# A change to a kernel

A Trainium2 kernel in raw Bass. Each change is traced through the code before it is run; then its result is given, and at the end why.

## The inputs

From the reference program:

~~~python
D_MODEL = 1024
BATCH = 1
SEQ = 512
DEPTH = 1
N_META = 16
D_MIX = 2 * D_MODEL
D_SSD = D_MIX // 2
SSD_HEAD_DIM = 64
SSD_HEADS = D_SSD // SSD_HEAD_DIM
SSD_GROUPS = 2
SSD_HEADS_PER_GROUP = SSD_HEADS // SSD_GROUPS
SSD_STATE = 128
SSD_CONV = 4
SSD_CHUNK = 256
D_XBC = D_SSD + 2 * SSD_GROUPS * SSD_STATE
D_S5 = D_MIX - D_SSD
S5_GROUP_WIDTH = 16
S5_GROUPS = D_S5 // S5_GROUP_WIDTH
S5_STATE = 64
D_FF = 4 * D_MODEL
D_IN_PROJ = D_SSD + D_XBC + SSD_HEADS + D_S5
NORM_EPS = 1e-5
DT_MIN = 0.001
DT_MAX = 0.1
_first_inputs = first_inputs
_narrow_inputs = first_inputs
DEPTH_2 = 2
CTX_LEN = 256
GRID_W = 64
CONV_DIM = 512
CONV_K = 31
NA_HEADS = 8
HEAD_DIM = 64
NA_DIM = NA_HEADS * HEAD_DIM
NA_KH_MAX = 8
NA_KW = 16
ROPE_THETA = 10000.0
FFN_DIM = 2816
FFN_CONV_K = 3
N_BRANCH = 2
EPS = 1e-6
GLU_END = 2 * CONV_DIM
QKV_END = GLU_END + 3 * NA_DIM
IN_DIM = QKV_END + N_BRANCH * D_MODEL
_drawn_inputs = setup_inputs
def setup_inputs(seed=0):
    out = dict(first_inputs(seed))
    for name, value in second_inputs(seed + 1).items():
        if name != "x":
            out[name + "_2"] = value
    return out
def setup_inputs(seed=0):
    import zlib
    import numpy as np
    out = dict(_drawn_inputs(seed))
    spreads = {}
    factors = {'lam_re': 6.675,
     'ctx_2': 2.748,
     'norm1_g_2': 8.0,
     'conv_dw_b_2': 8.0,
     'conv_ln_g_2': 8.0,
     'conv_ln_b_2': 8.0,
     'na_rpb_2': 8.0,
     'norm2_g_2': 6.392,
     'ffn_dw_b_2': 6.896,
     'final_norm_g_2': 2.837}
    for name, (base, spread) in spreads.items():
        noise = np.random.default_rng([zlib.crc32(name.encode()), seed]).standard_normal(out[name].shape)
        drawn = base * np.exp(spread * noise) if base else spread * noise
        out[name] = jnp.asarray(drawn.astype(out[name].dtype))
    for name, factor in factors.items():
        out[name] = (out[name] * factor).astype(out[name].dtype)
    return out
~~~

## The kernel

This version passes the check below. Parts that the changes do not touch are left out, as marked.

~~~python
import math
import numpy as np
import concourse.bass as bass
import concourse.mybir as mybir
from concourse.alu_op_type import AluOpType as ALU
F32 = mybir.dt.float32
F32R = mybir.dt.float32r
ACT = mybir.ActivationFunctionType
AX = mybir.AxisListType
P = 128
DM = 1024
NT = DM // P
# ... lines 13 to 21 left out
LB = 8
# ... lines 23 to 29 left out
NH, DH = 8, 64
FF2_TILES = 22
CHUNKS2 = [(0, 8), (8, 8), (16, 6)]
GW, GH = 64, 8
NEG = -1e30
ROUND = 12582912.0
TWO_PI_HI, TWO_PI_LO = 6.28125, 2 * math.pi - 6.28125
R = 4
CREDIT = 4
# ... lines 39 to 44 stand in the diff
MIX = {2: (4, 0), 3: (5, 1)}
VEC = {}
def vec_layout():
    at = 0
    for name, n in ([("g_mix", 8), ("cw0", 12), ("cw1", 12), ("cw2", 12), ("cw3", 12), ("cb", 12),
                     ("dtb", 1), ("alog", 1), ("dskip", 8), ("g_ssd", 8), ("b_glu", 16), ("g_s5", 8),
                     ("g_mlp", 8), ("g_final", 8), ("gf2", 8), ("c", 16), ("eps5", 1), ("eps6", 1), ("halfpi", 1), ("one", 1)]
                    + [(f"{n}{l}", k) for l in range(2) for n, k in
                       (("bada", 48), ("n1", 8), ("n2", 8), ("dw", 4 * KTAP), ("dwb", 4), ("lng", 4), ("lnb", 4),
# ... lines 54 to 60 left out
class Steps:
    def __init__(self, sem, names, first=0):
        self.sem, self.names, self.n = sem, names, len(names)
        self.first, self.taken = first, 0
    def part(self, passes):
# ... lines 66 to 70 left out
    def past(self, step, i=0, back=0):
        return (i + (self.first + CREDIT - back)) * self.n + self.names.index(step) + 1
def build(nc, A, out):
    base, K = 16640, 1024
    def at(name, shape, offset, dt=F32):
        assert base + offset + int(np.prod(shape[1:])) * 4 <= 229368, name
        return nc.alloc_sbuf_tensor_at(name, shape, dt, offset=base + offset, align_bytes=4)
    def sem(name):
        return nc.alloc_semaphore(name)
    def steps(name, *names):
        s = Steps(sem(name), names)
        every_steps.append(s)
        return s
    every_steps = []
    wraw = at("wraw", [P, R, 8, P], 0)
    whi = at("whi", [P, R, 8, P], 16 * K, F32R)
    wlo = at("wlo", [P, R, 8, P], 32 * K, F32R)
    O_H, O_HC, O_X = 48 * K, 64 * K, 72 * K
    res = at("res", [P, NT, SEQ], O_H)
    resc = at("resc", [P, NT, CTX], O_HC)
# ... lines 91 to 94 left out
    O_HL = O_HH + 16 * K
    hhi = at("hhi", [P, NT, SEQ], O_HH, F32R)
    hlo = at("hlo", [P, NT, SEQ], O_HL, F32R)
    O_C = O_HL + 16 * K
# ... lines 99 to 101 left out
    O_M = O_V + NVEC * 4
    mod = at("mod", [P, 2, 48, 2], O_M)
    cs = at("cs", [P, 8, 2], O_M + 768)
    gm = at("gm", [P, 2, 2, 8, 2], O_M + 832)
    O_KC = O_M + 832 + 256
    kctx = at("kctx", [P, 4, CTX], O_KC)
    vctx = at("vctx", [P, 2, CONV], O_KC + 4 * K)
    SC = O_KC + 8 * K
    ps = nc.alloc_psum_tensor("ps", [P, 8, 512], F32)
# ... lines 111 to 118 left out
    def col(name, k=0):
        return vec[:, bass.ds(VEC[name][0] + k, 1)]
    def colr(name, n, k=0):
        return vec[:, VEC[name][0] + k:VEC[name][0] + k + n]
    landed = [sem(f"w_landed{s}") for s in range(R)]
    hi_done = [sem(f"w_hi{s}") for s in range(R)]
    lo_done = [sem(f"w_lo{s}") for s in range(R)]
    unit_done = [sem(f"unit_done{s}") for s in range(R)]
    acc_free = [sem(f"acc_free{s}") for s in range(R)]
    s_in = sem("inputs_landed")
    s_cst = sem("const_landed")
# ... lines 130 to 135 stand in the diff
        else:
            with eng.Fori(0, n) as i:
                body(i)
    def acc(s, T):
        return ps[:, 2 * s, 0:T] if T <= 512 else ps[:, 2 * s:2 * s + 2, 0:HALF]
    def flat(ap, T):
        return ap if T <= 512 else ap.rearrange("p (a b) -> p a b", a=2)
    def split_hi(act, g, i=0, rb=0):
# ... lines 144 to 150 stand in the diff
        if g >= N_UNITS:
            return
        s, rnd = slot(g, i, rb)
        pool.wait_ge(hi_done[s], rnd + 1)
        pool.tensor_tensor(wlo[:, s], wraw[:, s], whi[:, s].bitcast(F32), ALU.subtract).then_inc(lo_done[s], 1)
    def pool_units(pool, U, n, per=4):
        def body(i):
            for j in range(per):
                split_lo(pool, U + j + R, i, per // R)
        loop(pool, n, body)
    def act_units(act, U, n, per=4):
        def body(i):
            for j in range(per):
                split_hi(act, U + j + R, i, per // R)
# ... lines 165 to 171 stand in the diff
        for kt in range(nk):
            if ready is not None:
                ready(kt)
            first, end = kt == 0, kt == nk - 1
            if dual:
                parts = [(s + R * (kt // 4), 0, T)]
                first, end = kt % 4 == 0, kt % 4 == 3
            for bank, a, b in parts:
                o = ps[:, bank, 0:b - a]
# ... lines 181 to 183 left out
        last.then_inc(unit_done[s], 1)
    def read_out(g, i=0, rb=0, back=0):
        return slot(g, i, rb)[1] + 2 - back
    def all_freed(eng, U):
        for s in range(R):
            eng.wait_ge(acc_free[s], (U - 1 - s) // R + 2 if U > s else 1)
    NS = SC + 32 * K
# ... lines 191 to 194 left out
    n_sq, n_acc, n_sum, n_root, n_t, n_hi, n_lo, n_fin = (
        steps("norm_square", "sq"), steps("norm_squares_added", "acc"), steps("norm_sum", "sum"),
        steps("norm_root", "root"), steps("norm_scaled", "t"), steps("norm_hi", "hi"),
        steps("norm_lo", "lo"), steps("norm_in_place", "fin"))
    def norm_act(act, n, src, T, eps, ready=None, split=True, shift=None, dst=None):
        for kt in range(NT):
# ... lines 201 to 224 left out
        for kt in range(NT):
# ... lines 226 to 246 left out
        for kt in range(NT):
# ... lines 248 to 268 left out
    uT = at("uT", [P, NT, TM], SC)
    xbc = at("xbc", [P, XBC_TILES, NCH * CHUNK], SC + 4 * NT * TM)
# ... lines 271 to 277 left out
    s_conv = steps("conv", "conv")
    s_cz = sem("conv_pads_zero")
    s_dta, s_dtd = steps("dt_scalar", "exp", "ln"), steps("dt_vector", "absneg", "dt")
    s_xbc = steps("xbc_ready", "x")
    def proj_pe(pe):
# ... lines 283 to 285 left out
        for kt in range(NT):
# ... lines 287 to 290 left out
        loop_u(U_Z, 2, SEQ, N_META)
    def proj_act(act):
        def u_body(i):
            for j in range(4):
                s, rnd = slot(U_U + j, i, 1)
                act.wait_ge(unit_done[s], rnd + 2)
# ... lines 297 to 299 left out
        s, rnd = slot(U_DT)
        act.wait_ge(unit_done[s], rnd + 2)
# ... lines 302 to 309 left out
        def x_body(i):
            for j in range(4):
                m = i * 4 + j
                s, rnd = slot(U_XBC + j, i, 1)
                act.wait_ge(unit_done[s], rnd + 2)
# ... lines 315 to 320 left out
        def z_body(i):
            for j in range(4):
                s, rnd = slot(U_Z + j, i, 1)
                act.wait_ge(unit_done[s], rnd + 2)
                act.activation(zs[:, i * 4 + j], acc(s, SEQ), ACT.Silu).then_inc(acc_free[s], 1)
                split_hi(act, U_Z + j + R, i, 1)
        loop(act, 2, z_body)
    def proj_dve(dve):
# ... lines 329 to 343 left out
        def body(i):
            for j in range(4):
                m = i * 4 + j
                dve.wait_ge(acc_free[(U_XBC + j) % R], read_out(U_XBC + j, i, 1))
                dve.wait_ge(s_xbc.sem, s_xbc.past("x", m, 2))
                o = cac[:, j % 2]
                dve.tensor_scalar(o, cin[:, j % 2, 0:TM], col("cw0", m), col("cb", m), ALU.mult, ALU.add)
                for k in range(1, 4):
                    dve.drain()
                    ins = dve.scalar_tensor_tensor(o, cin[:, j % 2, k:k + TM], col(f"cw{k}", m), o, ALU.mult, ALU.add)
# ... lines 354 to 380 stand in the diff
                g = colr(f"n{k + 1}{l}", 8).unsqueeze(2).to_broadcast([P, 8, 2])
                dve.tensor_scalar(gm[:, l, k], mod[:, l, off:off + 8], 1.0, None, ALU.add)
                dve.drain()
                ins = dve.tensor_tensor(gm[:, l, k], gm[:, l, k], g, ALU.mult)
        ins.then_inc(s_ad, 1)
    Y = at("Y", [P, NT, NCH * CHUNK], O_HC)
    XS = O_X + 12288
    xc = at("xc", [P, XBC_TILES, CHUNK], XS)
    xdt = at("xdt", [P, 16, HEAD], XS + 6144)
    xe = at("xe", [P, 16, HEAD], XS + 10240)
    btok = at("btok", [P, 2, STATE], XS + 14336)
    cbm = at("cbm", [P, 2, CHUNK], XS + 15360)
    st = at("st", [P, 16, HEAD], XS + 16384)
    wd = at("wd", [P, 16, CHUNK], O_H)
    ce = at("ce", [P, 16, CHUNK], O_H + 8 * K)
    eb = at("eb", [P, 16, CHUNK], O_HH)
    d_v = steps("ssd_vector", "xc", "bt", "xdt", "dl", "xe", "wm", "yo", "state")
    d_p = steps("ssd_tensor", "xt", "bt", "bc", "y", "st")
    d_a = steps("ssd_scalar", "e", "w", "dte")
# ... lines 400 to 405 stand in the diff
            for m in range(8):
                last = pe.transpose(ps[:, m // 4, (m % 4) * P:(m % 4 + 1) * P], xc[:, m], ident)
            last.then_inc(d_p.sem, 1)
            for g in range(2):
                pe.transpose(ps[:, 2, g * P:(g + 1) * P], xc[:, 8 + g], ident)
            for k in range(2):
                pe.transpose(ps[:, 2, 256 + 16 * k:272 + 16 * k], ads[:, k], ident[0:16, 0:16])
            for g in range(2):
                last = pe.matmul(ps[:, 3, g * P:(g + 1) * P], xc[:, 8 + g], xc[:, 10 + g], start=True, stop=True)
            last.then_inc(d_p.sem, 1)
            for h in range(16):
                last = pe.matmul(bc[:, h], ident[0:16, h:h + 1].to_broadcast([16, P]), ads[:, 0], start=True, stop=True)
            last.then_inc(d_p.sem, 1)
            pe.wait_ge(d_v.sem, d_v.past("wm", c))
            pe.wait_ge(d_g.sem, d_g.past("ce", c))
            for h in range(16):
                o = ps[64 * (h % 2):64 * (h % 2) + 64, h // 8, (h // 2 % 4) * P:(h // 2 % 4 + 1) * P]
                pe.matmul(o, xdt[:, h], wd[:, h], start=True, stop=False)
                last = pe.matmul(o, st[:, h], ce[:, h], start=False, stop=True)
            last.then_inc(d_p.sem, 1)
            for g in range(2):
                last = pe.matmul(ps[:, 2 + g], btok[:, g], xe[:, 8 * g:8 * g + 8].rearrange("p a b -> p (a b)"),
                                 start=True, stop=True)
            last.then_inc(d_p.sem, 1)
        loop(pe, NCH, body)
    def ssd_act(act):
        def body(c):
            act.wait_ge(d_p.sem, d_p.past("bc", c))
            act.wait_ge(d_v.sem, d_v.past("state", c, 1))
            act.activation(eb[:, :], bc, ACT.Exp).then_inc(d_a.sem, 1)
            act.wait_ge(d_v.sem, d_v.past("dl", c))
            act.activation(wd[:, :], wd[:, :], ACT.Exp).then_inc(d_a.sem, 1)
            act.activation(dte[:, :], dte[:, :], ACT.Exp).then_inc(d_a.sem, 1)
        loop(act, NCH, body)
    def ssd_pool(pool):
        def body(c):
            pool.wait_ge(d_a.sem, d_a.past("e", c))
            pool.wait_ge(d_v.sem, d_v.past("xc", c))
            pool.wait_ge(d_p.sem, d_p.past("y", c, 1))
            for g in range(2):
                h = slice(8 * g, 8 * g + 8)
                ins = pool.tensor_tensor(ce[:, h], eb[:, h], xc[:, 10 + g].unsqueeze(1).to_broadcast([P, 8, CHUNK]), ALU.mult)
# ... lines 448 to 453 stand in the diff
            t = bass.ds(c * CHUNK, CHUNK)
            dve.wait_ge(d_p.sem, d_p.past("y", c, 1))
            dve.wait_ge(d_g.sem, d_g.past("ce", c, 1))
            dve.tensor_copy(ads[:, :], ad[:, :, t])
            dve.tensor_copy(xc[:, :], xbc[:, :, t]).then_inc(d_v.sem, 1)
            dve.drain()
            dve.wait_ge(d_p.sem, d_p.past("bt", c))
            dve.wait_ge(d_p.sem, d_p.past("st", c, 1))
# ... lines 462 to 491 left out
        all_freed(dve, U_OUT1)
        dve.tensor_tensor(Y[:, :, CHUNK:], Y[:, :, CHUNK:], zs[:, :], ALU.mult).then_inc(s_yg.sem, 1)
        dve.drain()
    s_yg = steps("ssd_gated", "gated")
# ... lines 496 to 501 left out
    def add_dve(dve, U, n, dst, T, gate=None):
        def body(i):
            for j in range(4):
                s, rnd = slot(U + j, i, 1)
                dve.wait_ge(unit_done[s], rnd + 2)
                m = i * 4 + j
                d = dst[:, m, 0:T]
                if gate is None:
                    ins = dve.tensor_tensor(d, d, ps[:, s, 0:T], ALU.add)
                else:
                    ins = dve.scalar_tensor_tensor(d, ps[:, s, 0:T], gate(m), d, ALU.mult, ALU.add)
                ins.then_inc(acc_free[s], 1)
        loop(dve, n, body)
        dve.drain()
    Z1, Z2, ZB = O_HC, SC + 4 * NT * TM, O_KC
# ... lines 517 to 533 left out
    ka = at("ka", [16, 8, LB, 16], Z2 + 20320)
# ... lines 535 to 541 left out
    e_pa, e_pv = steps("s5_param_scalar", "step", "mag", "sin"), steps("s5_param_vector", "ls", "angle", "done")
    f_v = steps("s5_vector", "ba", "u2s", "ka", "rot", "sp", "y2s", "lo")
    f_p = steps("s5_tensor", "u2", "bat", "k", "u3", "w", "y", "yt")
    f_a = steps("s5_scalar", "us", "bat", "u3", "g", "hi")
# ... lines 546 to 571 left out
    def s5_param_dve(dve):
        dve.wait_ge(s_5in, 48)
        s, rnd = slot(U_OUT1 + 7)
        dve.wait_ge(unit_done[s], rnd + 2)
# ... lines 576 to 640 left out
    def s5_dve(dve):
        def body(i):
            pr = bass.ds(i * 4, 4)
# ... lines 644 to 665 left out
            ins.then_inc(f_v.sem, 1)
            dve.drain()
            dve.wait_ge(f_p.sem, f_p.past("u2", i))
            dve.tensor_copy(u2[0:NB].rearrange("p g k h -> p k g h"),
                                    ps[0:NB, 4:6].rearrange("p a (k g h) -> p (a k) g h", k=4, g=8)).then_inc(f_v.sem, 1)
            dve.wait_ge(f_p.sem, f_p.past("k", i))
            dve.wait_ge(f_d, (i + 1) * 128)
            dve.tensor_tensor(dd[:, :], ident[0:16, 0:16].unsqueeze(1).to_broadcast([16, 8, 16]),
                              d5[:, bass.ds(i * 8, 8)].unsqueeze(2).to_broadcast([16, 8, 16]), ALU.mult)
            dve.tensor_copy(ka[:, :], ps[0:16, 2:4].rearrange("p a (g k h) -> p (a g) k h", g=4, k=8))
            dve.drain()
            dve.tensor_tensor(ka[:, :, 0], ka[:, :, 0], dd[:, :], ALU.add).then_inc(f_v.sem, 1)
# ... lines 678 to 687 left out
            dve.tensor_tensor(td, wr, ei, ALU.mult).then_inc(f_v.sem, 1)
# ... lines 689 to 698 left out
            dve.tensor_tensor(tc, sv[:, 0], ei, ALU.mult)
            dve.tensor_tensor(td, sv[:, 1], er, ALU.mult)
            dve.drain()
            n = NB - 1
            dve.tensor_tensor(spv[:, 0, :, 1:], ta[:, :, 0:n], tb[:, :, 0:n], ALU.subtract)
            dve.tensor_tensor(spv[:, 1, :, 1:], tc[:, :, 0:n], td[:, :, 0:n], ALU.add).then_inc(f_v.sem, 1)
            dve.drain()
            dve.wait_ge(f_p.sem, f_p.past("y", i))
            dve.tensor_copy(y2[0:NB].rearrange("p k g h -> p g k h"),
# ... lines 708 to 713 stand in the diff
        pe.wait_ge(s_m0, 1)
        all_freed(pe, U_GLU)
        def body(i):
            pe.wait_ge(f_a.sem, f_a.past("us", i))
            pe.wait_ge(f_v.sem, f_v.past("rot", i, 1))
            for k in range(LB):
                kk = LB - 1 - k
                last = pe.transpose(ps[0:NB, 4 + kk // 4, (kk % 4) * P:(kk % 4 + 1) * P], us[:, k::LB], ident)
            last.then_inc(f_p.sem, 1)
            pe.wait_ge(f_v.sem, f_v.past("ba", i))
# ... lines 724 to 728 left out
            pe.wait_ge(f_v.sem, f_v.past("ka", i, 1))
# ... lines 730 to 735 left out
            pe.wait_ge(f_v.sem, f_v.past("u2s", i))
            pe.wait_ge(f_v.sem, f_v.past("y2s", i, 1))
            for g in range(8):
                last = pe.transpose(ps[:, 6 + g // 4, (g % 4) * NB:(g % 4 + 1) * NB],
                                    u2[0:NB, g].rearrange("p k h -> p (k h)"), ident[0:NB, 0:NB])
            last.then_inc(f_p.sem, 1)
            pe.wait_ge(f_a.sem, f_a.past("u3", i))
            for p in range(4):
                for r in range(2):
                    for g in range(2):
# ... lines 746 to 751 stand in the diff
                o = ps[0:NB, 6 + p // 2, (p % 2) * 256:(p % 2 + 1) * 256]
                for r in range(2):
                    pe.matmul(o, spv[:, r, p], cab[:, r, p, :, 1:9].rearrange("p g k h -> p g (k h)"), start=r == 0, stop=False)
# ... lines 755 to 765 stand in the diff
        def body(i):
            act.wait_ge(f_p.sem, f_p.past("u2", i, 1))
            act.activation(us[:, :], uT[:, i], ACT.Copy).then_inc(f_a.sem, 1)
            act.wait_ge(f_p.sem, f_p.past("bat", i))
            act.activation(bat[:, :], ps[:, 0:2].rearrange("p r (q m) -> p r q m", q=4), ACT.Copy).then_inc(f_a.sem, 1)
            act.wait_ge(f_p.sem, f_p.past("u3", i))
            act.wait_ge(f_p.sem, f_p.past("y", i, 1))
            act.activation(u3[:, :].rearrange("p (a g) c -> p a (g c)", a=2),
                                   ps[:, 6:8, 0:4 * NB], ACT.Copy).then_inc(f_a.sem, 1)
            act.wait_ge(f_v.sem, f_v.past("ka", i))
            act.wait_ge(f_p.sem, f_p.past("y", i, 1))
            for k in range(LB):
                r0 = 16 * (LB - 1 - k)
                act.dma_start(mt[r0:r0 + 16, :, 16 * k:], ka[:, :, 0:LB - k].rearrange("p g k h -> p g (k h)")).then_inc(f_d, 16)
            act.wait_ge(f_p.sem, f_p.past("yt", i))
            act.wait_ge(f_v.sem, f_v.past("lo", i, 1))
            for b in range(2):
                ins = act.activation(yg[:, :].rearrange("p (c k) -> p k c", k=LB)[:, 4 * b:4 * b + 4],
                                     ps[:, b, 0:4 * NB].rearrange("p (k c) -> p k c", k=4)[:, :, NB0:], ACT.Gelu)
            ins.then_inc(f_a.sem, 1)
            act.drain()
            act.activation(hhi[:, i], yg[:, :], ACT.Copy).then_inc(f_a.sem, 1)
        loop(act, NT, body)
    def s5_ready(pe):
        return lambda kt: pe.wait_ge(f_v.sem, f_v.past("lo", kt))
    sgl = at("sgl", [P, 2, SEQ], SC + 16 * K)
    s5o = at("s5o", [P, NT, SEQ], SC)
    def pairs_pe(pe, U, n, xh, xl, T):
        loop(pe, n, lambda i: [pe_unit(pe, U + j, i, 1, xh, xl, T) for j in range(4)])
    def glu_act(act):
        act.wait_ge(f_v.sem, f_v.past("lo", NT - 1))
        def body(i):
            for j in range(2):
                split_hi(act, U_GLU + 2 * j + R, i, 1)
                s, rnd = slot(U_GLU + 2 * j + 1, i, 1)
                act.wait_ge(unit_done[s], rnd + 2)
                act.wait_ge(acc_free[(U_GLU + 2 * j) % R], read_out(U_GLU + 2 * j, i, 1, 1))
                act.activation(sgl[:, j], ps[:, s, :], ACT.Sigmoid, bias=col("b_glu", i * 2 + j + 8)).then_inc(acc_free[s], 1)
                split_hi(act, U_GLU + 2 * j + 1 + R, i, 1)
        loop(act, 4, body)
    def glu_dve(dve):
        def body(i):
            for j in range(2):
                s, rnd = slot(U_GLU + 2 * j, i, 1)
                dve.wait_ge(unit_done[s], rnd + 2)
                dve.wait_ge(acc_free[(U_GLU + 2 * j + 1) % R], read_out(U_GLU + 2 * j + 1, i, 1))
                ins = dve.scalar_tensor_tensor(s5o[:, i * 2 + j], ps[:, s, :], col("b_glu", i * 2 + j), sgl[:, j], ALU.add, ALU.mult)
                ins.then_inc(acc_free[s], 1)
            dve.drain()
        loop(dve, 4, body)
    rl = at("rl", [P, 2, SEQ], SC)
    m_v, m_h, m_l = steps("mlp_square", "v"), steps("mlp_hi", "hi"), steps("mlp_lo", "lo")
    rv = at("rv", [P, 2, SEQ], SC + 4 * K)
# ... lines 819 to 827 left out
        for kt in range(NT):
            normed("mlp")(pe)(kt)
        loop(pe, 4, chunk)
    def mlp_act(act):
        act.wait_ge(n_hi.sem, n_hi.past("hi", hi_before[NORM["mlp"]] + NT - 1))
        def chunk(c):
            for m in range(8):
                s, rnd = slot(U_FF + m, c, 4)
                act.wait_ge(unit_done[s], rnd + 2)
# ... lines 837 to 845 left out
    def mlp_dve(dve):
        def chunk(c):
# ... lines 848 to 855 left out
            for m in range(8):
                s, rnd = slot(U_FF + 8 + m, c, 4)
                dve.wait_ge(unit_done[s], rnd + 2)
# ... lines 859 to 862 left out
    qT = at("qT", [P, 4, SEQ], SC)
    kT = at("kT", [P, 4, 6 * P], SC + 8 * K)
    vT = at("vT", [P, 6, CONV], SC + 20 * K)
    pex = at("pex", [P, 2, SEQ], O_HH)
    pT = at("pT", [P, 2, SEQ], O_HH + 4 * K)
    osb = at("osb", [P, 4, CONV], SC + 40 * K + 768)
    sm = at("sm", [P, 3, 2], SC + 48 * K + 768)
    biasb = at("biasb", [P, 2, 4, 2 * P], O_HH + 8 * K)
    qst = at("qst", [P, SEQ], O_HL + 8 * K)
    kst = at("kst", [P, 6 * P], O_HL + 10 * K)
    kcs = at("kcs", [P, CTX], O_HL + 13 * K)
    raw = at("raw", [P, 2, SEQ], O_HL + 8 * K)
    rt = at("rt", [P, 2, SEQ], O_HL + 12 * K)
    vraw = at("vraw", [P, 2, SEQ], O_HH + 8 * K)
    ub = at("ub", [P, 4, SEQ + 2 * PADT], SC + 32 * K)
    co = at("co", [P, 4, SEQ], O_HH)
    cn = at("cn", [P, 4, SEQ], SC + 32 * K)
    gs = at("gs", [P, 2, SEQ], O_HH + 8 * K)
    mhi = at("mhi", [P, NT, SEQ], SC, F32R)
    mlo = at("mlo", [P, NT, SEQ], SC + 16 * K, F32R)
    gt = at("gt", [P, 2 * NT, SEQ], SC)
    mv = at("mv", [P, 2, SEQ], SC + 40 * K)
    fa = at("fa", [P, 2, 2, SEQ], SC)
    fs = at("fs", [P, 2, 2, SEQ], SC + 8 * K)
    lsq = at("lsq", [P, 4, SEQ], SC + 40 * K)
    lmu = at("lmu", [P, SEQ], O_HL)
    lrs = at("lrs", [P, SEQ], O_HL + 2 * K)
    s_bias = sem("attn_bias_landed")
    shared = {}
    U_KV = N_B1 + 2 * N_LAYER
    class Pass:
        def __init__(self, key, layer, lat, U):
# ... lines 895 to 900 left out
            def s(name, *names, passes):
                if name not in shared:
                    shared[name] = steps(name, *names)
                return shared[name].part(passes if full or name[:3] in ("qk_", "v_r", "v_t", "v_d") else 0)
# ... lines 905 to 917 left out
            self.f_a, self.f_v, self.f_h = (s("ffn_a", "a", "g", passes=22), s("ffn_v", "h", "lo", passes=22),
# ... lines 919 to 921 left out
        def gain(self, k):
            return lambda kt: gm[:, self.l, k, kt, self.ci:self.ci + 1]
        def modv(self, part):
            return lambda kt: mod[:, self.l, bass.ds(part * 8 + kt, 1), self.ci]
# ... lines 926 to 933 left out
        for kt in range(NT):
# ... lines 935 to 961 left out
    def inproj_act(act, p, glu=True):
        T = p.T
        if glu:
            def gb(i):
                for j in range(2):
                    m = i * 2 + j
                    split_hi(act, p.U + 2 * j + R, i, 1)
                    s, rnd = slot(p.U + 2 * j + 1, i, 1)
                    act.wait_ge(unit_done[s], rnd + 2)
# ... lines 971 to 974 left out
            def qb(i):
                for j in range(4):
                    s, rnd = slot(p.U + 8 + j, i, 1)
                    act.wait_ge(unit_done[s], rnd + 2)
# ... lines 979 to 985 left out
        else:
            for j in range(4):
                s, rnd = slot(p.U + j)
                act.wait_ge(unit_done[s], rnd + 2)
# ... lines 990 to 995 left out
        for j in range(4):
            s, rnd = slot(Uv + j)
            act.wait_ge(unit_done[s], rnd + 2)
# ... lines 999 to 1004 left out
    def inproj_dve(dve, p, glu=True):
        T = p.T
        if glu:
            dve.memset(ub[:, :, 0:PADT], 0.0)
            dve.memset(ub[:, :, PADT + T:2 * PADT + T], 0.0)
            def gb(i):
                for j in range(2):
                    m = i * 2 + j
                    s, rnd = slot(p.U + 2 * j, i, 1)
                    dve.wait_ge(unit_done[s], rnd + 2)
# ... lines 1015 to 1018 left out
        if p.lat:
            for part, dst in ((0, qT), (1, kT)):
                def qb(j2, part=part, dst=dst):
                    for jj in range(2):
                        j = j2 * 2 + jj
                        m = part * 4 + j
# ... lines 1025 to 1028 left out
                        if part == 0:
# ... lines 1030 to 1063 left out
    def conv_dve(dve, p):
# ... lines 1065 to 1068 left out
        def tap(k):
            for m in range(4):
                o = co[:, m, 0:T]
                dve.scalar_tensor_tensor(o, ub[:, m, bass.ds(k + 1, T)], col(f"dw{l}", k * 4 + 4 + m), o, ALU.mult, ALU.add)
# ... lines 1073 to 1081 left out
        ins = dve.tensor_tensor(cn_(p), co[:, :, 0:T], ps[:, 7, 0:T].unsqueeze(1).to_broadcast([P, 4, T]), ALU.subtract)
# ... lines 1083 to 1120 left out
    def attn_pe(pe, p):
        nj, W, nb = attn(p)
        n = 2 * nj
        all_freed(pe, p.U + 20)
        def body(hp):
# ... lines 1126 to 1144 left out
            def values(u):
# ... lines 1146 to 1148 left out
                for b in range(nb):
                    c = bass.ds(hp * P + 64 * h, 64)
# ... lines 1151 to 1172 left out
    def attn_act(act, p):
# ... lines 1174 to 1176 left out
        def body(hp):
            if p.lat:
                act.wait_ge(p.a_max.sem, p.a_max.past("max", hp * n, 1))
                act.dma_start(biasb[:, :], A["attn_bias"][p.l, hp]).then_inc(s_bias, 16)
            def exps(u):
                act.wait_ge(p.a_max.sem, p.a_max.past("max", hp * n + u))
                act.wait_ge(p.a_out.sem, p.a_out.past("out", hp * n + u, 2))
                act.activation(pex[:, u % 2, 0:W], ps[:, 4 + u % 2, 0:W], ACT.Exp, bias=sm[:, 0, u % 2:u % 2 + 1],
                               accum_out=sm[:, 1, u % 2:u % 2 + 1]).then_inc(p.a_exp.sem, 1)
            exps(0)
            for u in range(n):
                if u + 1 < n:
                    exps(u + 1)
                act.wait_ge(p.a_turn.sem, p.a_turn.past("turned", hp * n + u))
                act.wait_ge(p.a_pv.sem, p.a_pv.past("values", hp * n + u, 2))
                act.activation(pT[:, u % 2, 0:W], ps[:, 6 + u % 2, 0:W], ACT.Copy).then_inc(p.a_pt.sem, 1)
# ... lines 1193 to 1198 left out
    def attn_dve(dve, p):
        nj, W, nb = attn(p)
        n = 2 * nj
        def body(hp):
# ... lines 1203 to 1218 left out
            def outp(u):
# ... lines 1220 to 1224 left out
                dve.tensor_scalar(osb[:, j, bass.ds(hp * P + 64 * h, 64)], ps[:, u % 2, 0:64],
# ... lines 1226 to 1244 left out
    def gates_act(act, p):
        def body(i):
            for j in range(4):
                s, rnd = slot(p.U + 20 + j, i, 1)
                act.wait_ge(unit_done[s], rnd + 2)
                act.activation(gt[:, i * 4 + j, 0:p.T], ps[:, s, 0:p.T], ACT.Sigmoid).then_inc(acc_free[s], 1)
                split_hi(act, p.U + 20 + j + R, i, 1)
# ... lines 1252 to 1256 left out
        def body(i):
            for j in range(4):
                m = i * 4 + j
                split_hi(act, p.U + 36 + j + R, i, 1)
                act.wait_ge(p.m_v.sem, p.m_v.past("v", m))
                act.activation(mhi[:, m, 0:p.T], mv[:, j % 2, 0:p.T], ACT.Copy).then_inc(p.m_h.sem, 1)
        loop(act, 2, body)
    def merge_dve(dve, p):
        T = p.T
        all_freed(dve, p.U + 36)
        def body(i):
            for j in range(4):
                m = i * 4 + j
                s, rnd = slot(p.U + 36 + j, i, 1)
                dve.wait_ge(unit_done[s], rnd + 2)
                gc, ga = gt[:, m, 0:T], gt[:, m + NT, 0:T]
                dve.tensor_tensor(gc, ps[:, s, 0:T], gc, ALU.mult)
                dve.tensor_tensor(ga, ps[:, s + R, 0:T], ga, ALU.mult).then_inc(acc_free[s], 1)
                dve.drain()
                v = mv[:, j % 2, 0:T]
                dve.tensor_tensor(v, gc, ga, ALU.add).then_inc(p.m_v.sem, 1)
                dve.wait_ge(p.m_h.sem, p.m_h.past("hi", m))
                dve.tensor_tensor(mlo[:, m, 0:T], v, mhi[:, m, 0:T].bitcast(F32), ALU.subtract).then_inc(p.m_v.sem, 1)
        loop(dve, 2, body)
    def ffn_units(p):
        U = p.U + 52
# ... lines 1283 to 1285 left out
    def ffn_pe(pe, p):
        n1 = p.norm(1)
        for kt in range(NT):
            pe.wait_ge(n_lo.sem, n_lo.past("lo", hi_before[n1] + kt))
        for U, D, t0, n in ffn_units(p):
            loop(pe, n // 2, lambda i: [pe_unit(pe, U + j, i, 1, xhi, xlo, p.T) for j in range(4)])
            for kt in range(n):
                pe.wait_ge(p.f_v.sem, p.f_v.past("lo", t0 + kt))
            loop(pe, 2, lambda i: [pe_unit(pe, D + j, i, 1, hhi, hlo, p.T, n) for j in range(4)])
    def ffn_act(act, p):
        T, l = p.T, p.l
        for U, D, t0, n in ffn_units(p):
            def body(i):
                for j in range(2):
                    t = i * 2 + (t0 + j)
                    for k, name in enumerate("ag"):
                        s, rnd = slot(U + 2 * j + k, i, 1)
                        act.wait_ge(unit_done[s], rnd + 2)
                        act.wait_ge(p.f_v.sem, p.f_v.past("h", t, 2))
                        act.activation(fa[:, j, k, 0:T], ps[:, s, 0:T], ACT.Identity,
                                                 scale=col(f"fw1{l}", t + 22 * k), bias=col(f"fb{l}", t + 22 * k)).then_inc(p.f_a.sem, 1)
                        split_hi(act, U + 2 * j + k + R, i, 1)
                    act.wait_ge(acc_free[(U + 2 * j + 1) % R], read_out(U + 2 * j + 1, i, 1))
                    act.activation(fs[:, j, 0, 0:T], fa[:, j, 1, 0:T], ACT.Silu).then_inc(p.f_h.sem, 1)
                    act.wait_ge(p.f_v.sem, p.f_v.past("h", t))
                    act.activation(hhi[:, i * 2 + j, 0:T], fs[:, j, 1, 0:T], ACT.Copy).then_inc(p.f_h.sem, 1)
            loop(act, n // 2, body)
            act_units(act, D, 2)
    def ffn_dve(dve, p, last=False):
        T, l = p.T, p.l
        for U, D, t0, n in ffn_units(p):
            def body(i):
                for j in range(2):
                    t = i * 2 + (t0 + j)
                    for k, name in enumerate("ag"):
                        s = slot(U + 2 * j + k)[0]
                        dve.wait_ge(p.f_a.sem, p.f_a.past(name, t))
                        o = fa[:, j, k]
                        dve.scalar_tensor_tensor(o[:, 1:T], ps[:, s, 0:T - 1], col(f"fw0{l}", t + 22 * k), o[:, 1:T], ALU.mult, ALU.add)
                        dve.drain()
                        ins = dve.scalar_tensor_tensor(o[:, 0:T - 1], ps[:, s, 1:T], col(f"fw2{l}", t + 22 * k), o[:, 0:T - 1], ALU.mult, ALU.add)
                        ins.then_inc(acc_free[s], 1)
                    dve.wait_ge(p.f_h.sem, p.f_h.past("silu", t))
                    dve.tensor_tensor(fs[:, j, 1, 0:T], fs[:, j, 0, 0:T], fa[:, j, 0, 0:T], ALU.mult).then_inc(p.f_v.sem, 1)
                    dve.wait_ge(p.f_h.sem, p.f_h.past("hi", t))
                    h = i * 2 + j
                    dve.tensor_tensor(hlo[:, h, 0:T], fs[:, j, 1, 0:T], hhi[:, h, 0:T].bitcast(F32), ALU.subtract).then_inc(p.f_v.sem, 1)
            loop(dve, n // 2, body)
            add_dve(dve, D, 2, p.res, T, gate=p.modv(5))
    passes = [Pass("c0", 0, False, N_B1), Pass("l0", 0, True, N_B1 + N_LAYER),
              Pass("c1", 1, False, U_KV), Pass("l1", 1, True, U_KV + 8)]
    assert N_UNITS == U_KV + 8 + N_LAYER
    added = {"c0b": N_B1 + 44, "c1a": N_B1 + N_LAYER - 8, "l0b": N_B1 + N_LAYER + 44,
# ... lines 1339 to 1361 left out
    with nc.Block() as setup:
        @setup.gpsimd
        def _(pool):
            for s in every_steps:
                s.credit(pool)
            for s in range(R):
                pool.nop().then_inc(unit_done[s], 1)
                pool.nop().then_inc(acc_free[s], 1)
            pool.nop().then_inc(f_d, 128)
    with nc.Block() as block:
        @block.sync
        def _(sp):
            sp.dma_start(xin[:, :], A["x0T"]).then_inc(s_in, 16)
# ... lines 1375 to 1383 stand in the diff
                for j in range(n - n % R, n):
# ... lines 1385 to 1399 stand in the diff
            segment(U_KV + 8, N_B1 + N_LAYER, N_LAYER)
            sp.wait_ge(n_fin.sem, n_fin.past("fin", 2 * NT - 1))
            sp.dma_start(out, res[:, :]).then_inc(s_out, 16)
            sp.wait_ge(s_out, 16)
        @block.tensor
        def _(pe):
# ... lines 1406 to 1412 stand in the diff
            add_pe(pe, U_OUT1, 2, hhi, hlo, SEQ, ready=normed("ssd")(pe))
            s5_pe(pe)
            for kt in range(NT):
                pe.wait_ge(f_v.sem, f_v.past("lo", kt))
            pairs_pe(pe, U_GLU, 4, hhi, hlo, SEQ)
            norm_pe(pe, NORM["s5"], SEQ)
            add_pe(pe, U_OUT2, 2, xhi, xlo, SEQ, ready=normed("s5")(pe))
            norm_pe(pe, NORM["mlp"], SEQ)
            mlp_pe(pe)
            norm_pe(pe, NORM["final1"], SEQ)
            for p in passes:
                full = p.key != "c1"
                norm_all("pe", p, 0)(pe)
                inproj_pe(pe, p, full)
                if full:
# ... lines 1428 to 1436 left out
        def _(act):
            act.wait_ge(s_cst, 32)
            act.activation(cs[:, :], colr("c", 16).rearrange("p (k c) -> p k c", c=2), ACT.Silu).then_inc(s_cs, 1)
# ... lines 1440 to 1447 left out
            act.dma_start(res[:, :], A["x0T"][:, :, N_META:]).then_inc(s_x, 16)
            norm_act(act, NORM["ssd"], ysrc, SEQ, "eps5", ready=lambda e, kt: e.wait_ge(s_yg.sem, s_yg.past("gated")), dst=(hhi, hlo))
            act.wait_ge(n_lo.sem, n_lo.past("lo", 2 * NT - 1))
            act.dma_start(pm[:, 0:3], A["s5_lam"]).then_inc(s_5in, 16)
            act.dma_start(bc5[:, :], A["s5_bc"]).then_inc(s_5in, 16)
            act.dma_start(d5[:, :], A["s5_d"]).then_inc(s_5in, 16)
            act_units(act, U_OUT1, 2)
# ... lines 1455 to 1457 left out
            norm_act(act, NORM["s5"], lambda kt: s5o[:, kt], SEQ, "eps5", ready=lambda e, kt: e.wait_ge(acc_free[(U_GLU + 2 * kt) % R], read_out(U_GLU + 2 * kt)))
# ... lines 1459 to 1461 left out
            norm_act(act, NORM["final1"], rsrc, SEQ, "eps5", ready=lambda e, kt: e.wait_ge(acc_free[(N_B1 - 8 + kt) % R], read_out(N_B1 - 8 + kt)), split=False)
            act.dma_start(resc[:, :], A["ctxT"]).then_inc(s_c, 16)
# ... lines 1464 to 1471 left out
                    merge_act(act, p)
                    act_units(act, p.U + 44, 2)
                    norm_all("act", p, 1)(act)
                    ffn_act(act, p)
            norm_act(act, NORM["final2"], rsrc, SEQ, "eps6", ready=lambda e, kt: e.wait_ge(acc_free[(N_UNITS - 8 + kt) % R], read_out(N_UNITS - 8 + kt)), split=False)
        @block.vector
        def _(dve):
            dve.wait_ge(s_cst, 32)
# ... lines 1480 to 1492 stand in the diff
            norm_dve(dve, NORM["mlp"], rsrc, SEQ, g1("g_mlp"))
            mlp_dve(dve)
            norm_dve(dve, NORM["final1"], rsrc, SEQ, g1("g_final"), split=False)
            dve.drain()
            for p in passes:
                full = p.key != "c1"
                norm_all("dve", p, 0)(dve)
                inproj_dve(dve, p, full)
# ... lines 1501 to 1505 left out
                    norm_all("dve", p, 1)(dve)
                    ffn_dve(dve, p)
            norm_dve(dve, NORM["final2"], rsrc, SEQ, g1("gf2"), split=False)
        @block.gpsimd
        def _(pool):
            for g in range(R):
                split_lo(pool, g)
            pool_units(pool, U_U, 2)
# ... lines 1514 to 1520 stand in the diff
    c[:, CONST["ident"]:][:, :P] = np.eye(P)
    c[:, CONST["ones"]:][:, :P] = 1 / DM
    c[:, CONST["ones512"]:][:, :P] = 1 / CONV
    c[:, CONST["tri"]:][:, :P] = i[:, None] <= i[None, :]
    r = np.zeros((P, P))
    for m in range(P):
        if m % 32 < 16:
            r[m + 16, m] = -1
# ... lines 1529 to 1543 left out
def unit_stream(a):
# ... lines 1545 to 1553 left out
    for part in (w[:, o_dt + 16:], dt, w[:, DM:o_dt], w[:, :DM]):
        for u in tiles(part):
# ... lines 1556 to 1570 left out
    assert len(units) == N_B1
# ... lines 1572 to 1643 left out
def arrays_of(a):
# ... lines 1645 to 1651 left out
    out = {
        "x0T": fm(h0), "ctxT": fm(a["ctx_2"][0]), "vecs": packed_vectors(a), "consts": consts(),
        "stream": unit_stream(a), "w_ada": np.concatenate([tiles(a["w_ada_2"][l]) for l in range(2)]),
# ... lines 1655 to 1657 left out
def kernel(**inputs):
# ... lines 1659 to 1662 left out
    A = {k: nc.dram_tensor(k, v.shape, F32, kind="ExternalInput").ap() for k, v in arrays.items()}
    out = nc.dram_tensor("outT", (P, NT, SEQ), F32, kind="ExternalOutput").ap()
    build(nc, A, out)
# ... lines 1666 to 1668 left out
~~~

## The check

Each version is built for the chip and then run in the instruction-level simulator with its race detector on. The run must end, and the outputs must be finite and agree with the reference within bounds. A version can fail by a data race, a semaphore race, a deadlock, NaN or inf, wrong values, a read of memory that it has not written, or a refusal by the build. The simulator fills memory that was never written with NaN and refuses most reads of bytes that still belong to an earlier tile.

## Change 1, to the kernel above

~~~diff
--- before.py
+++ after.py
@@ -39,6 +39,8 @@
 U_U, U_DT, U_XBC, U_Z = 0, 8, 9, 21
 U_OUT1, U_GLU, U_OUT2, U_FF = 29, 37, 53, 61
 N_B1 = U_FF + 4 * 16
+N_ADA = 2 * 48
+U_ADA = U_GLU + R
 N_LAYER = 20 + 24 + 8 + 16 + 8 + 16 + 8 + 12 + 8
 N_UNITS = N_B1 + 3 * N_LAYER + 8
 WIN_AT = [0, 1, 3, 4]
@@ -130,6 +132,8 @@
     s_out = sem("out_landed")
     def slot(g, i=0, rb=0):
         return g % R, g // R + i * rb
+    def raw_round(g, i=0, rb=0):
+        return slot(g, i, rb)[1] + (N_ADA // R if g >= U_ADA else 0)
     def loop(eng, n, body):
         if n == 1:
             body(0)
@@ -144,7 +148,7 @@
         if g >= N_UNITS:
             return
         s, rnd = slot(g, i, rb)
-        act.wait_ge(landed[s], (rnd + 1) * 16)
+        act.wait_ge(landed[s], (raw_round(g, i, rb) + 1) * 16)
         act.wait_ge(unit_done[s], rnd + 1)
         act.activation(whi[:, s], wraw[:, s], ACT.Copy).then_inc(hi_done[s], 1)
     def split_lo(pool, g, i=0, rb=0):
@@ -165,7 +169,7 @@
         loop(act, min(n, (N_UNITS - R - U) // per), body)
     def pe_unit(pe, g, i, rb, xh, xl, T, nk=8, ready=None, dual=False, wide=False, c0=0):
         s, rnd = slot(g, i, rb)
-        pe.wait_ge(lo_done[s], rnd + 1)
+        pe.wait_ge(lo_done[s], raw_round(g if g < U_GLU else g + R, i, rb) + (1 if g < U_GLU else 0))
         pe.wait_ge(acc_free[s], rnd + 1)
         parts = [(s, 0, T)] if not wide else [(2 * s, 0, T)] if T <= 512 else [(2 * s, 0, HALF), (2 * s + 1, HALF, TM)]
         last = None
@@ -354,27 +358,19 @@
                 ins.then_inc(s_conv.sem, 1)
                 dve.drain()
         loop(dve, 3, body)
-    AW = SC + 16 * K
-    s_al = [sem(f"ada_landed{s}") for s in range(4)]
-    s_ap, s_ad, s_cs = steps("ada_products", "m"), sem("ada_done"), sem("silu_c")
-    araw = at("araw", [P, 4, 8, P], O_HC)
-    def ada_pe(pe):
-        pe.wait_ge(s_cs, 1)
-        all_freed(pe, U_OUT1)
-        def body(i):
-            for s in range(4):
-                pe.wait_ge(s_al[s], (i + 1) * 16)
-                o = ps[:, 7, bass.ds((i * 4 + s) * 2, 2)]
-                for kt in range(8):
-                    last = pe.matmul(o, araw[:, s, kt], cs[:, kt], start=kt == 0, stop=kt == 7)
-                last.then_inc(s_ap.sem, 1)
-        loop(pe, 24, body)
+    s_ad, s_cs = sem("ada_done"), sem("silu_c")
+    def ada_pe(pe, i, part):
+        for j in range(R):
+            g = U_ADA + 4 * part + j
+            s, rnd = slot(g, i, 3)
+            pe.wait_ge(landed[s], (rnd + 1) * 16)
+            for kt in range(8):
+                last = pe.matmul(ps[:, 3, 8 * part + 2 * j:8 * part + 2 * j + 2], wraw[:, s, kt], cs[:, kt], start=kt == 0, stop=kt == 7)
+            last.then_inc(lo_done[s], 1)
     def ada_dve(dve):
-        dve.wait_ge(s_ap.sem, s_ap.past("m", 95))
-        v = ps[:, 7, 0:192].rearrange("p (l m c) -> p l m c", l=2, c=2)
         for l in range(2):
             b = colr(f"bada{l}", 48).unsqueeze(2).to_broadcast([P, 48, 2])
-            dve.tensor_tensor(mod[:, l], v[:, l], b, ALU.add)
+            dve.tensor_tensor(mod[:, l], mod[:, l], b, ALU.add)
         dve.drain()
         for l in range(2):
             for k, off in ((0, 8), (1, 32)):
@@ -400,6 +396,7 @@
     d_g = steps("ssd_gpsimd", "ce")
     bc = ps[:, 4:8].rearrange("p a (h l) -> p (a h) l", h=4)
     def ssd_pe(pe):
+        all_freed(pe, U_OUT1)
         def body(c):
             pe.wait_ge(d_v.sem, d_v.past("xc", c))
             pe.wait_ge(d_v.sem, d_v.past("state", c, 1))
@@ -448,6 +445,8 @@
             ins.then_inc(d_g.sem, 1)
         loop(pool, NCH, body)
     def ssd_dve(dve):
+        s, rnd = slot(U_Z + 7)
+        dve.wait_ge(unit_done[s], rnd + 2)
         dve.memset(st[:, :], 0.0)
         dve.wait_ge(s_xbc.sem, s_xbc.past("x", XBC_TILES - 1))
         def body(c):
@@ -708,6 +707,9 @@
                                     ps[0:NB, 6:8].rearrange("p a (g k h) -> p (a g) k h", g=4, k=8)).then_inc(f_v.sem, 1)
             dve.wait_ge(f_a.sem, f_a.past("hi", i))
             dve.tensor_tensor(hlo[:, i], yg[:, :], hhi[:, i].bitcast(F32), ALU.subtract).then_inc(f_v.sem, 1)
+            s, rnd = slot(U_ADA + 11, i, 3)
+            dve.wait_ge(lo_done[s], rnd + 1)
+            dve.tensor_copy(mod[:, :].rearrange("p l m c -> p (l m c)")[:, bass.ds(i * 24, 24)], ps[:, 3, 0:24])
             dve.drain()
         loop(dve, NT, body)
     def s5_pe(pe):
@@ -746,6 +748,8 @@
                         last = pe.matmul(ps[64 * g:64 * g + 64, 4 + r, p * NB:(p + 1) * NB],
                                          bat[:, r, p, 64 * g:64 * g + 64], u3[:, 2 * p + g], start=True, stop=True)
             last.then_inc(f_p.sem, 1)
+            pe.wait_ge(f_v.sem, f_v.past("ka", i))
+            ada_pe(pe, i, 0)
             pe.wait_ge(f_v.sem, f_v.past("sp", i))
             pe.wait_ge(f_d, (i + 2) * 128)
             for p in range(4):
@@ -755,11 +759,13 @@
                 for g in range(2):
                     last = pe.matmul(o[:, g * P:(g + 1) * P], u3[:, 2 * p + g], mt[:, 2 * p + g], start=False, stop=g == 1)
             last.then_inc(f_p.sem, 1)
+            ada_pe(pe, i, 1)
             pe.wait_ge(f_v.sem, f_v.past("y2s", i))
             for k in range(LB):
                 last = pe.transpose(ps[:, k // 4, (k % 4) * NB:(k % 4 + 1) * NB],
                                     y2[0:NB, k].rearrange("p g h -> p (g h)"), ident[0:NB, 0:NB])
             last.then_inc(f_p.sem, 1)
+            ada_pe(pe, i, 2)
         loop(pe, NT, body)
     def s5_act(act):
         act.wait_ge(s_m0, 1)
@@ -1375,9 +1381,9 @@
             sp.dma_start(vec[:, :], A["vecs"]).then_inc(s_cst, 16)
             sp.dma_start(cst[:, :], A["consts"]).then_inc(s_cst, 16)
             def load(g, row, i=0, rb=0):
-                s, rnd = slot(g, i, rb)
+                s = g % R
                 if g >= R:
-                    sp.wait_ge(lo_done[s], rnd)
+                    sp.wait_ge(lo_done[s], raw_round(g, i, rb))
                 sp.dma_start(wraw[:, s], A["stream"][row]).then_inc(landed[s], 16)
             def segment(g, row, n):
                 loop(sp, n // R, lambda i: [load(g + j, i * R + (row + j), i, 1) for j in range(R)])
@@ -1385,15 +1391,14 @@
                     load(g + j, row + j)
             for g in range(R):
                 load(g, g)
-            segment(R, R, U_OUT1)
-            s, rnd = slot(U_Z + 7)
-            sp.wait_ge(unit_done[s], rnd + 2)
+            segment(R, R, U_ADA - R)
             def ada(i):
-                for s in range(4):
-                    sp.wait_ge(s_ap.sem, s_ap.past("m", i * 4 + s, 4))
-                    sp.dma_start(araw[:, s], A["w_ada"][i * 4 + s]).then_inc(s_al[s], 16)
-            loop(sp, 24, ada)
-            segment(U_OUT1 + R, U_OUT1 + R, N_B1 - U_OUT1 - R)
+                for j in range(R):
+                    s, rnd = slot(U_ADA + j, i, 1)
+                    sp.wait_ge(lo_done[s], rnd)
+                    sp.dma_start(wraw[:, s], A["w_ada"][i * R + j]).then_inc(landed[s], 16)
+            loop(sp, N_ADA // R, ada)
+            segment(U_ADA, U_ADA, N_B1 - U_ADA)
             segment(N_B1, N_B1, N_LAYER)
             segment(N_B1 + N_LAYER, N_B1, N_LAYER)
             segment(U_KV, N_B1 + N_LAYER + 12, 8)
@@ -1406,7 +1411,6 @@
             pe.wait_ge(s_cst, 32)
             norm_pe(pe, NORM["mix"], TM)
             proj_pe(pe)
-            ada_pe(pe)
             ssd_pe(pe)
             norm_pe(pe, NORM["ssd"], SEQ)
             pe.wait_ge(d_v.sem, d_v.past("state", NCH - 1))
@@ -1480,13 +1484,13 @@
             dve.wait_ge(s_in, 16)
             norm_dve(dve, NORM["mix"], lambda kt: xin[:, kt], TM, g1("g_mix"))
             proj_dve(dve)
-            ada_dve(dve)
             ssd_dve(dve)
             norm_dve(dve, NORM["ssd"], ysrc, SEQ, g1("g_ssd"), dst=(hhi, hlo))
             dve.wait_ge(s_x, 16)
             add_dve(dve, U_OUT1, 2, res, SEQ)
             s5_param_dve(dve)
             s5_dve(dve)
+            ada_dve(dve)
             glu_dve(dve)
             norm_dve(dve, NORM["s5"], lambda kt: s5o[:, kt], SEQ, g1("g_s5"))
             add_dve(dve, U_OUT2, 2, res, SEQ)
@@ -1514,7 +1518,8 @@
             split_lo(pool, U_DT + R)
             pool_units(pool, U_XBC, 5)
             ssd_pool(pool)
-            pool_units(pool, U_OUT1, (N_UNITS - R - U_OUT1) // R)
+            pool_units(pool, U_OUT1, 2)
+            pool_units(pool, U_GLU, (N_UNITS - R - U_GLU) // R)
 def consts():
     c = np.zeros((P, NCONST), np.float32)
     i = np.arange(P)
~~~

### Trace

1. Hunks, in order.
   - Constants: N_ADA = 96, U_ADA = 41.
   - `raw_round`: unit round, plus 24 from unit 41 on.
   - `split_hi`: its `landed` wait. `pe_unit`: its `lo_done` wait.
   - `ada_pe`: now reads `wraw`, writes bank 3 columns 0:24, increments `lo_done`. `araw`, `s_al`, `s_ap` and the `s_cs` wait go. `ada_dve` adds the bias in place in `mod`.
   - `ssd_pe` gains `all_freed`; `ssd_dve` gains a `unit_done` wait.
   - `s5_dve` gains a copy from bank 3 to `mod`; `s5_pe` gains three `ada_pe` calls.
   - sync: `load`, segments, the ada loop. Call order on PE, DVE and gpsimd.

2. Do the raw rounds count right? Slot 1 holds units 1, 5, …, 37, which is rounds 0 to 9. The first ada load on it, `slot(U_ADA + j, i, 1)`, has round 10 and waits `lo_done[1] >= 10`, met after unit 37's `split_lo`. The last has round 33. Unit 41 has raw round 10 + 24 = 34 and waits for 34 = 10 splits + 24 ada tiles. Slot 0 holds units 0 to 40 (11 rounds), ada 11 to 34, and unit 44 has 35. The counts agree.

3. Does any loop cross 41 from a base below it? `segment(R, R, 37)` loads 4 to 39 in nine trips and 40 as remainder. `act_units(act, U_OUT1, 2)` splits 33 to 40. The pool loop is cut into 2 trips (33 to 40) and (493 − 4 − 37)//4 = 113 trips from 41; the old count was 115. None crosses.

4. `pe_unit`'s wait: unit 36 (slot 0) wants 9 + 1 = 10, as before. Unit 37 uses `raw_round(41)` = 34, which is 10 splits + 24 tiles. Unit 40 uses `raw_round(44)` = 35 = 11 + 24. Unit 41 uses `raw_round(45)` = 35 = 11 + 24. Correct.

5. Can two writers of `lo_done` meet one wait in either order? For slot 1 the pool's tenth increment frees the ada load, its landing frees the PE matmul, and the PE's increment frees the next load. Unit 41 loads only after count 34, and its split follows. Each count has one possible increment. Could split 41 overwrite `wlo[1]` before unit 37 reads it? `act.wait_ge(unit_done[s], rnd + 1)` needs 11 = one credit plus ten units, so it cannot.

6. Ada indices: `slot(g, i, 3)` for g = 41 + 4·part + j gives round 10 + part + 3i on slot 1, while the load of that round carries row 4·(part + 3i) + j. Trip 0 part 0 takes rows 0–3, trip 3 part 1 rows 40–43, trip 7 part 2 rows 92–95. The copy places columns 0:24 at i·24 of the flattened `mod`, so tile 12i + 4·part + j lands at its own pair. DVE waits `slot(U_ADA + 11, i, 3)`: slot 0, count 14 + 3i, which is 11 splits + 3(i + 1) tiles. This is the last tile issued, and the Trainium skill's tensor-engine page says matmuls complete in program order. So all 24 columns are present.

7. Is bank 3 free for part 0? The k products are read by `dve.tensor_copy(ka[:, :], ps[0:16, 2:4]...)`, and `pe.wait_ge(f_v.sem, f_v.past("ka", i))` follows that read. Later parts touch bank 3 only; the y product is in banks 6, 7 and the yt transposes in 0, 1. Each ada group closes before the next `start`, so clearing the bank's bits loses no sum.

8. Does the next trip's k product overwrite bank 3 before `mod` is copied? The printed wait for "ka" of the previous trip comes before the copy and does not cover it. However PE first waits `f_v.past("ba", i)`, and DVE reaches "ba" of trip i only after the copy and `dve.drain()` of trip i − 1. Trips 0 to 6 are ordered by that.

9. After trip 7 there is no next "ba". What orders the last copy with the PE? The DVE order is: `hlo[:, i]` subtract with `.then_inc(f_v.sem, 1)` ("lo"), then the `lo_done` wait, then `tensor_copy(mod..., ps[:, 3, 0:24])` with no increment. The PE then runs `pe.wait_ge(f_v.sem, f_v.past("lo", kt))` for kt 0 to 7, and `pairs_pe(pe, U_GLU, ...)` issues units 37, 38, 39, 40. Unit 39 is slot 3, so `parts = [(s, 0, T)]` writes all of bank 3.

10. Do unit 39's own waits close it? `lo_done[3] >= raw_round(43)` = 34 is reached by the PE's own ada increments. `acc_free[3] >= 10` is one credit plus units 3 to 35, nine of them, already demanded by `all_freed(pe, U_GLU)` before s5. The whi and wlo of unit 39 were split during OUT1. The next DVE increment after the copy that could reach PE comes from `ada_dve` or `glu_dve`; units 37 to 40 wait for neither. So the bank 3 write of unit 39 and the bank 3 read of trip 7 have no order. Lines 181 to 183 of `pe_unit` are left out; the printed waits stand before them.

11. Could time hide it? Units 37 and 38 come first on PE and DVE has only one short copy left, so values may well come out right, but that delay is not an order. The access is the same bytes and the same bank and quadrants, a PE write against a VectorE read, which the PSUM page of the Trainium skill counts as a collision if they meet.

12. Remaining places. The removed `s_cs` wait: the Silu is the first ACT activation, the later ACT results that PE waits for come after it, and the ACT queue is strict FIFO. `all_freed(pe, U_OUT1)` is kept in `ssd_pe`. `unit_done` for unit 28 covers `st` and `xc` writes over PE inputs, replacing what `ada_dve` implied. `ada_dve` follows the last copy with a drain. Operands are fp32 from SBUF into PSUM, legal, and no cycle appears: part 0's "ka" needs the u2 transposes and k products issued earlier, the previous trip's DMAs and other work of the previous trip, none of it behind part 0.

13. Weighing: counts, indices and slots hold, and no hang or wrong index was found. The one fault is the last `mod` copy, issued after the "lo" increment that releases GLU. It exists on every schedule as an unordered pair, so the race detector is expected to report bank 3 between the DVE copy and unit 39's matmul.

Verdict before the run: it fails with a data race (chance of passing: 13 in 100).

### Result

The version failed with a data race.

~~~text
PsumBankConflict: PSUM bank conflict (core 0): PE WRITE(ps) and the earlier DVE READ(ps) both use PSUM bank 3, partitions 0-31, and nothing orders them: the earlier instruction is DVE instruction #765 and engine PE is only synchronized with DVE instructions through #764.
Prior Instruction I-12582 : DVE TensorCopy out=[dt.float32@mod_60_set:R[DVE_tmp_12587][[192, 128], [1, 24]]] in=[dt.float32@ps_set+1536:[[4096, 128], [1, 24]]] 
Current Instruction I-1696 :  PE Matmult wait:S[acc_free3]>=R[PE_tmp_1641] out=[dt.float32@ps_set+1536:[[4096, 128], [1, 512]]] in=[dt.float32r@hhi_56_set:[[4096, 128], [1, 512]], dt.float32r@whi_50_set+3072:[[4096, 128], [1, 128]]] start_tensor_calc=True stop_tensor_calc=False tile_size=(128, 128) tile_position=(0, 0) 
~~~

## Trying a fix

Steps 9 and 10 found this pair: DVE #765 is the last `mod` copy, `through #764` is the "lo" subtract, and I-1696 is unit 39 writing bank 3. The copy must precede the increment that PE awaits; reordering them costs no new semaphore or count.

~~~diff
--- before.py
+++ after.py
@@ -706,9 +706,9 @@
             dve.tensor_copy(y2[0:NB].rearrange("p k g h -> p g k h"),
                                     ps[0:NB, 6:8].rearrange("p a (g k h) -> p (a g) k h", g=4, k=8)).then_inc(f_v.sem, 1)
-            dve.wait_ge(f_a.sem, f_a.past("hi", i))
-            dve.tensor_tensor(hlo[:, i], yg[:, :], hhi[:, i].bitcast(F32), ALU.subtract).then_inc(f_v.sem, 1)
             s, rnd = slot(U_ADA + 11, i, 3)
             dve.wait_ge(lo_done[s], rnd + 1)
             dve.tensor_copy(mod[:, :].rearrange("p l m c -> p (l m c)")[:, bass.ds(i * 24, 24)], ps[:, 3, 0:24])
+            dve.wait_ge(f_a.sem, f_a.past("hi", i))
+            dve.tensor_tensor(hlo[:, i], yg[:, :], hhi[:, i].bitcast(F32), ALU.subtract).then_inc(f_v.sem, 1)
             dve.drain()
         loop(dve, NT, body)
~~~

The "lo" increment now follows the copy in DVE order, and PE waits for "lo" of trip 7 before unit 37, so unit 39 is ordered after the read of bank 3. The counts stay the same. The later "lo" closes no printed cycle: part 2 needs only its loads, "y2s" and earlier PE work. The remaining risk is a second fault in the later stream rounds, which this stop may have hidden; their printed counts agree. Chance of passing: 87 in 100.

The patched version passed the check.

The run confirms that the order closes the race and that no cycle appears in the simulator; the patched version was not run on a chip. The patch cures the fault. It gives up an overlap: each `hlo` subtract now waits for part 2's matmuls. "The copy must precede the increment that PE awaits": a new increment on the copy, awaited by PE, would also serve.

## Why change 1 failed

The deciding rule is the simulator's: a PE write and a DVE read of one PSUM bank and quadrant need an order. The Trainium skill's PSUM page makes such a meeting on one bank and quadrant a real collision. Before the change, bank 3's last printed DVE read in S5 was the `ka` copy, ahead of "lo".

On a chip (not run) the short copy would likely finish during units 37 and 38, yet nothing guarantees it.

The trace in hindsight. Steps 8 to 10 decided it, and they hold. Recounted: raw rounds 34 and 35, 113 and 115 pool trips, rows 40–43 and 92–95, count 14 + 3i, 33 // 4 + 2 = 10; all agree. The result settles the bank 3 doubt of steps 9 to 11. The patched version passes without restoring the `s_cs` wait on PE, which supports step 12 in the simulator only. Step 12's remark that unit 28's `unit_done` covers the `st` and `xc` writes leans on layouts in left-out lines, and step 11's timing remark is an estimate.

To carry over. When work that reads a PSUM bank, or any memory that is written again, is moved to the end of a loop body, check that the read precedes an increment that the next writer waits for, and check the last trip separately, since no following trip's handshake covers it.
